# A change to a kernel

A Trainium2 kernel in raw Bass. Each change is traced through the code before it is run; then its result is given, and at the end why.

## The inputs

From the reference program:

~~~python
D_MODEL = 1024
BATCH = 1
SEQ = 256
DEPTH = 1
HEAD_DIM = 64
N_BRANCHES = 4
BRANCH_WIDTH = D_MODEL // 4
A_HEADS = BRANCH_WIDTH // HEAD_DIM
A_PATTERNS = ((128, 1), (512, 4), (2048, 16))
A_BLOCK = 128
B_HEADS = BRANCH_WIDTH // HEAD_DIM
B_LATENT = D_MODEL // 16
IDX_HEADS = 8
IDX_DIM = 32
TOPK_MAX = 256
TOPK_DIV = 4
Q_BLOCK = 128
C_HEADS = 4
C_KEY_DIM = 32
C_VAL_DIM = BRANCH_WIDTH // C_HEADS
C_GATE_RANK = 16
C_GATE_TAU = 16.0
C_CHUNK = 64
D_HEADS = 4
D_HEAD_SIZE = BRANCH_WIDTH // D_HEADS
D_DECAY_RANK = 16
D_ICLR_RANK = 16
D_GATE_RANK = 32
D_GN_EPS = 64e-5
D_IN_WIDTH = 3 * BRANCH_WIDTH + D_DECAY_RANK + D_ICLR_RANK + D_GATE_RANK
RPB_BUCKETS = 32
RPB_MAX_DIST = 2048
RPB_HEADS = A_HEADS + B_HEADS
MOE_GROUPS = 4
MOE_PER_GROUP = 8
MOE_EXPERTS = MOE_GROUPS * MOE_PER_GROUP
MOE_TOPK = 2
MOE_HIDDEN = 256
DN_ALPHA = (2 * DEPTH) ** 0.25
DN_BETA = (8 * DEPTH) ** -0.25
LN_EPS = 1e-5
IN_WIDTH = sum(w for _, w in IN_SPLITS)
DEPTH_2 = 2
GRID_W = 64
def setup_inputs(seed=0):
    out = dict(first_inputs(seed))
    for name, value in second_inputs(seed + 1).items():
        if name != "x":
            out[name + "_2"] = value
    return out
def setup_inputs(seed=0):
    import zlib
    import numpy as np
    out = dict(_drawn_inputs(seed))
    spreads = {}
    factors = {'b_kv_gain': 5.534,
     'c_a_up': 2.863,
     'c_norm_gain': 4.887,
     'd_w2': 4.626,
     'd_a0': 6.289,
     'd_k_k': 8.0,
     'd_k_a': 4.491,
     'd_gn_w': 6.473,
     'd_gn_b': 8.0,
     'ln_b': 3.063,
     'router_g_bias': 8.0,
     'router_e_bias': 7.97,
     'ctx_2': 5.646,
     'l0_q_gain_2': 8.0,
     'l0_k_gain_2': 8.0,
     'l0_rpb_2': 8.0,
     'l0_ln1_b_2': 2.796,
     'l0_conv_b_2': 8.0,
     'l0_ln2_b_2': 2.796,
     'l1_cq_gain_2': 8.0,
     'l1_ckv_gain_2': 8.0,
     'l1_w_uq_2': 5.625,
     'l1_ln1_b_2': 2.926,
     'l1_conv_b_2': 36.273,
     'l1_ln2_b_2': 2.868}
    for name, (base, spread) in spreads.items():
        noise = np.random.default_rng([zlib.crc32(name.encode()), seed]).standard_normal(out[name].shape)
        drawn = base * np.exp(spread * noise) if base else spread * noise
        out[name] = __import__('jax').numpy.asarray(drawn.astype(out[name].dtype))
    for name, factor in factors.items():
        out[name] = (out[name] * factor).astype(out[name].dtype)
    return out
~~~

## The kernel

This version passes the check below. Parts that the changes do not touch are left out, as marked.

~~~python
import math
from contextlib import ExitStack
import numpy as np
import concourse.bass as bass
from concourse import mybir
F32 = mybir.dt.float32
F32R = mybir.dt.float32r
ALU = mybir.AluOpType
ACT = mybir.ActivationFunctionType
AX = mybir.AxisListType
P = 128
D = 1024
KC = D // P
S = 256
NBANK = 8
RING = 6
SPLIT_RING = 3
BLOCKS = 8
TILE = BLOCKS * P
NP = 3
NEG = -1e30
HEAD_SCALE = 64 ** -0.5
MLA_SCALE = 96 ** -0.5
TAKEN = -3e38
ALPHA1 = 2.0 ** 0.25
ALPHA2 = 4.0 ** 0.25
EXPERTS = 32
FF = 22
HF = FF // 2
ADA = 6 * D
CH = 64
NCH = S // CH
KEEP = 64
W_DECAY = math.exp(-0.5)
IN_NAMES = (("a_q", 256), ("a_k", 256), ("a_v", 256), ("b_q", 256), ("b_ckv", 64), ("b_iq", 256), ("b_ik", 32),
            ("b_iw", 8), ("c_q", 128), ("c_k", 128), ("c_v", 256), ("c_a", 16), ("c_g", 256), ("d", 832),
            ("gate", 4096))
IN_OFF = {}
# ... lines 39 to 42 left out
IN_BLOCKS = ["iq0", "iq1", "ik", "iw", "ckv", "bq0", "bq1", "small", "dr0", "dr1", "dk0", "dk1", "dv0", "dv1",
             "cq", "ck", "cv0", "cv1", "cg0", "cg1", "aq0", "aq1", "ak0", "ak1", "av0", "av1"]
R_W, R_A, R_G, R_C = 0, 32, 64, 96
def stream_plan():
    order = [("in", 26), ("ada0", ADA // 128), ("ada1", ADA // 128), ("merge", 40), ("out", 8)]
    order += [("moe", 6 * EXPERTS)]
    order += [("l0in", 18), ("l0out", 8), ("l0upA", 24), ("l0downA", HF), ("l0upB", 20), ("l0downB", HF)]
    order += [("l1in", 9), ("l1uq", 12), ("l1ukv", 4), ("l1out", 8), ("l1upA", 24), ("l1downA", HF), ("l1upB", 20),
              ("l1downB", HF)]
    first, at = {}, 0
    for name, n in order:
        first[name] = at
        at += n
    return first, at, dict(order)
SPLIT = ("in", "ada0", "ada1", "merge", "out", "moe", "l0in", "l0out", "l0upA", "l0downA", "l0upB", "l0downB", "l1in", "l1uq", "l1out", "l1upA", "l1downA", "l1upB", "l1downB")
UP_A = HF + 1
def moe_tiles():
    tiles = []
    for e in range(EXPERTS):
        tiles += [("gate", e), ("up", e)]
        if e:
            tiles.append(("down", e - 1))
    return tiles + [("down", EXPERTS - 1)]
def columns(items):
    at, out = 0, {}
    for name, n in items:
        out[name] = (at, n)
        at += n
    return out, at
CONST_ITEMS = [("ident", 128), ("ones", 128), ("blockones", 128), ("zeros", 128), ("rot", 128),
# ... lines 73 to 75 left out
PARAM_ITEMS = [("kv_gain", 1), ("c_a_bias", 1), ("c_norm_gain", 2), ("d_mu", 7), ("d_w0", 2), ("d_a0", 2),
# ... lines 77 to 84 left out
CONST, NCONST = columns(CONST_ITEMS)
PARAM, NPARAM = columns(PARAM_ITEMS)
def build(nc, wall, consts, params, xin, ctxin, rpb_pad, out, upto=99):
# ... lines 88 to 93 left out
    def run_end(t):
        while t < n_tiles and (t in split_at) == ((t - 1) in split_at or t == 0):
            t += 1
        return t
    with ExitStack() as ctx:
        def sb(name, shape, dtype=F32):
            return ctx.enter_context(nc.sbuf_tensor(name, shape, dtype))
        def as_f32r(name, cols):
            return nc.alloc_sbuf_tensor_at(name, [P, cols], F32R, offset=nc.sbuf_base - 4 * cols)
        sems = {}
        def sem(name):
            if name not in sems:
                sems[name] = ctx.enter_context(nc.semaphore(name))
            return sems[name]
# ... lines 108 to 112 left out
        XC = sb("XC", [P, KC, 2 * S])
        XCR = nc.alloc_sbuf_tensor_at("XC_f32r", [P, KC, 2 * S], F32R, offset=nc.sbuf_base - 4 * KC * 2 * S)
        x_hi = XCR[:, :, S:2 * S]
        BIG = sb("BIG", [P, 3 * 4096])
        BIGR = as_f32r("BIG_f32r", 3 * 4096)
        lnst = sb("lnst", [P, 3, 512])
        lnst_f32r = as_f32r("lnst_f32r", 1536)
        MOD = sb("MOD", [P, 2, 48, 2])
        SC1 = sb("SC1", [P, 2, 2, 8, 2])
        SV = sb("SV", [P, 96])
        arena_n = 17472
        AR = sb("AR", [P, arena_n])
        ARR = as_f32r("AR_f32r", arena_n)
        ada_mat = sb("ada_mat", [P, 2, P])
        ps = [ctx.enter_context(nc.psum_tensor(f"bank{b}", [P, 512], F32))[:, :] for b in range(NBANK)]
        def c_(name):
            o, n = CONST[name]
            return con[:, o:o + n]
        def p_(name):
            o, n = PARAM[name]
            return par[:, o:o + n]
        class Arena:
            def __init__(self, region, size, start=0, region_f32r=None):
                self.region, self.size, self.at, self.region_f32r = region, size, start, region_f32r
            def take_f32r(self, *shape):
                return self.take(*shape, region=self.region_f32r)
            def take(self, *shape, region=None):
                n = int(np.prod(shape))
                a = (self.region if region is None else region)[:, self.at:self.at + n]
                self.at += n
                assert self.at <= self.size, (self.at, self.size)
                if len(shape) == 1:
                    return a
                names = "abcde"[:len(shape)]
                return a.rearrange(f"p ({' '.join(names)}) -> p {' '.join(names)}",
                                   **{k: v for k, v in zip(names[1:], shape[1:])})
        Z = BIG[:, 0:4096]
        SQ = BIG[:, 4096:8192]
        HB = BIG[:, 8192:12288]
        X1 = XC[:, :, 0:S]
        a1 = Arena(AR, arena_n, 0, ARR)
        F = {}
# ... lines 155 to 165 left out
        DZ = {n: a1.take(2, S) for n in ("w", "a", "g")}
# ... lines 167 to 182 left out
        C = {n: cC.take(S) for n in ("zb", "ab", "ln", "la", "cum", "ec", "en", "ed", "qd", "ki", "kd")}
# ... lines 184 to 190 left out
        DD = {n: bD.take(2, S) for n in ("lw", "cum", "cm1", "e1", "e2", "e3", "kk", "kp", "b", "Bh", "Kh", "t")}
# ... lines 192 to 197 left out
        U = {n: dU.take(8, CH) for n in ("N", "A", "GRB", "GAK", "GRK", "Vt", "Bt", "Kt")}
# ... lines 199 to 213 left out
        ys_hi, ys_lo = [BIGR[:, o:o + 2048].rearrange("p (n k t) -> p n k t", n=4, k=2) for o in (0, 2048)]
        def ln_bufs(n):
            z = Z[:, 0:KC * n].rearrange("p (k t) -> p k t", k=KC)
            sq = SQ[:, 0:KC * n].rearrange("p (k t) -> p k t", k=KC)
            return z, sq
# ... lines 219 to 227 left out
        def in_split(n):
            return [BIGR[:, o:o + KC * n].rearrange("p (k t) -> p k t", k=KC) for o in (8192, 4096)]
# ... lines 230 to 266 left out
        scr_t5 = nc.dram_tensor("t5_rows", [8, P, 512], F32, kind="Internal").ap()
        scr_na = nc.dram_tensor("na_rows", [8, CH, 896], F32, kind="Internal").ap()
        scr_ada = nc.dram_tensor("ada_results", [2, 4, ADA], F32, kind="Internal").ap()
        scr_gate = nc.dram_tensor("gate_rows", [EXPERTS, S], F32, kind="Internal").ap()
        bank_ready = [sem(f"bank_ready{b}") for b in range(NBANK)]
# ... lines 272 to 277 left out
        def spec(q, k, v, o, bias=None, nk=S):
            return dict(q=q, k=k, v=v, o=o, bias=bias, nk=nk)
# ... lines 280 to 310 left out
        def att_order(st, n):
            for i in range(n + NP):
                if st == "att3" and i % 2 == 0 and i < n:
                    yield ("kT", i // 2)
                if i < n:
                    yield (st, "S", i)
                if 0 <= i - NP + 1 < n:
                    yield (st, "T", i - NP + 1)
                if 0 <= i - NP < n:
                    yield (st, "O", i - NP)
        before_ = {"att1": 0, "att2": len(att1), "att3": len(att1) + len(att2)}
        exp_before = {"att1": 0, "att2": len(att1), "att3": len(att1) + 16}
        def nth(which):
            return KC * "abcdef".index(which)
        FAM1 = ["N", "A", "GRB", "GAK", "GRK", "Vt", "Bt", "Kt"]
        FAM2 = ["D2", "D2t", "Z1", "W1", "D4", "D4t", "Z2", "W2", "D8", "D8t", "Z3", "W3", "Pm", "Pt", "P2t", "Y1", "T"]
        plan = []
        def add(*names):
            plan.extend(names)
# ... lines 330 to 375 left out
        job, at, uses = {}, 0, [0] * NBANK
# ... lines 377 to 388 left out
        def bank(eng, name):
            b, use = job[name]
            eng.wait_ge(bank_ready[b], use)
            return ps[b]
        def evacuated(eng, name):
            b, use = job[name]
            eng.wait_ge(bank_free[b], use)
        def frees(ins, name):
            ins.then_inc(bank_free[job[name][0]], 1)
        def bc(ap, n):
            return ap.unsqueeze(1).broadcast_to([ap.shape[0], n, ap.shape[1]])
# ... lines 400 to 429 left out
        def _(gp_):
            gp_.wait_ge(w_ready[3], 16)
            gp_.dma_start(scr_na, bass.AP(rpb_pad.tensor, 0, [[896, 8], [0, CH], [1, 896]])).then_inc(sem("na_rows"), 16)
            gp_.wait_ge(sem("t5_row_ready"), 1)
            for h in range(8):
# ... lines 435 to 437 left out
            for i in range(2):
                src = bass.AP(scr_t5.tensor, 255 - P * i, [[511, P], [P * 512, 8], [1, S]])
                gp_.dma_start(bias1[:, :, i, :], src).then_inc(sem("bias1"), 16)
            for l in range(2):
                for g in range(ADA // 512):
# ... lines 443 to 454 left out
            gp_.wait_ge(sem("gate_rows"), 16)
            gp_.dma_start(gate_bc, bass.AP(scr_gate.tensor, 0, [[0, P], [S, EXPERTS], [1, S]])).then_inc(sem("gate_bc"), 16)
            gp_.wait_ge(sem("na_rows"), 16)
            gp_.wait_ge(sem("moe_hidden"), EXPERTS)
            for h in range(8):
                for i in range(2):
                    for r in range(2):
                        src = bass.AP(scr_na.tensor, h * CH * 896 + (3 - 2 * i - r) * P + 63,
                                      [[895, CH], [P, 4], [1, CH]])
                        dst = na_bias[64 * r:64 * r + 64, h, i, :].rearrange("p (a b) -> p a b", a=4)
                        gp_.dma_start(dst, src).then_inc(sem("na_bias"), 16)
        @block.tensor
        def _(pe):
            state = {"tile": None, "held": 1, "pending": None, "at": 0}
            def open_(name):
                b, use = job[name]
                while plan[state["at"]] in ("MOE", "BANK4"):
                    state["at"] += 1
                assert plan[state["at"]] == name, (plan[state["at"]], name)
                state["at"] += 1
                if use > 1:
                    pe.wait_ge(bank_free[b], use - 1)
                return ps[b]
            def mm(o, lhsT, rhs, start=True, stop=True, done=None, **kw):
                ins = nc.tensor.matmul(o, lhsT, rhs, start=start, stop=stop, **kw)
                note(ins, done)
            def note(ins, done):
                if done is not None:
                    ins.then_inc(bank_ready[job[done][0]], 1)
                elif state["pending"] is not None:
                    ins.then_inc(*state["pending"])
                    state["pending"] = None
            def release():
                if state["held"]:
                    free = w_used if state["tile"] in split_at else w_free
                    more = 0
                    if state["pending"] is not None:
                        assert state["pending"][0] is free
                        more = state["pending"][1]
                    state["pending"] = (free, state["held"] + more)
                    state["held"] = 0
# ... lines 496 to 509 left out
            def hold(stage, n0, n):
                ws = [tile(stage, n0)]
                for q in range(1, n):
                    t = first[stage] + n0 + q
                    if q < n - 1:
                        pe.wait_ge(w_ready[t % RING], 16 * (t // RING + 1))
                    ws.append(ring[:, t % RING, :])
                state["tile"], state["held"] = first[stage] + n0 + n - 1, n
                return ws
            def held_last():
                pe.wait_ge(w_ready[state["tile"] % RING], 16 * (state["tile"] // RING + 1))
            def split_sum(o, a, b_, start, stop, done=None, **kw):
                for n, (l, r) in enumerate(((a[0], b_[1]), (a[1], b_[0]), (a[0], b_[0]))):
                    ins = nc.tensor.matmul(o, l, r, start=start and n == 0, stop=stop and n == 2, **kw)
                    if n == 2 and done is not None:
                        ins.then_inc(done, 1)
                    elif n == 0:
                        note(ins, None)
            def split_product(o, w, blk, x_hi, x_lo, start, stop, done=None, **kw):
                cs = slice(blk * P, (blk + 1) * P)
                split_sum(o, (w[0][:, cs], w[1][:, cs]), (x_hi, x_lo), start, stop, done, **kw)
            def split_linear(name, stage, n0, nk, x, o, each=None):
                for k in range(nk):
                    if each is not None:
                        pe.wait_ge(each[0], each[1] + k + 1)
                    w = tile(stage, (n0 + k) // BLOCKS)
                    split_product(o, w, (n0 + k) % BLOCKS, x[0][:, k, :],
                                  x[1][k] if isinstance(x[1], list) else x[1][:, k, :], k == 0, k == nk - 1,
                                  bank_ready[job[name][0]] if k == nk - 1 else None)
            def wblk(stage, n):
                return tile(stage, n // BLOCKS)[:, (n % BLOCKS) * P:(n % BLOCKS + 1) * P]
            def linear(name, stage, n0, nk, x, o=None, done=True):
                b = open_(name) if o is None else o
                for k in range(nk):
                    mm(b, wblk(stage, n0 + k), x(k), k == 0, k == nk - 1, name if done and k == nk - 1 else None)
            def transpose(o, i, ident, done=None):
                note(nc.tensor.transpose(o, i, ident), done)
            ident = c_("ident")
            def attention(st, specs, before, ukv=None):
                for item in att_order(st, len(specs)):
                    if item[0] == "kT":
# ... lines 551 to 557 left out
                        continue
                    _, what, i = item
                    s = specs[i]
                    b = open_(item)
                    nk = s["nk"]
                    if what == "S":
                        before(i)
                        mm(b[:, 0:nk], s["q"], s["k"], done=item)
                    elif what == "T":
                        pe.wait_ge(sem("att_probs"), before_[st] + i + 1)
                        Pb = att1_P if st == "att1" else att2_P
                        for t in range(nk // P):
                            transpose(b[:, t * P:(t + 1) * P], Pb[:, i % NP, t * P:(t + 1) * P], ident,
                                      item if t == nk // P - 1 else None)
                    else:
                        evacuated(pe, (st, "T", i))
                        PT = att1_PT if st == "att1" else att2_PT
                        r0 = 64 * (s["o"].start_partition() // 64)
                        for t in range(nk // P):
                            mm(b[r0:r0 + 64, 0:P], s["v"][t], PT[:, i % NP, t, :], t == 0, t == nk // P - 1,
                               item if t == nk // P - 1 else None)
            def norm_sums(which, n):
                z, sq = ln_bufs(n)
                release()
                for what, src in (("mean", z), ("var", sq)):
                    b = open_((what, which))
                    for k in range(KC):
                        pe.wait_ge(sem(f"{what}_in"), nth(which) + k + 1)
                        mm(b[:, 0:n], c_("ones"), src[:, k, :], k == 0, k == KC - 1,
                           (what, which) if k == KC - 1 else None)
            for n, name in enumerate(IN_BLOCKS):
                if n == 11:
                    pe.wait_ge(sem("params_in"), 16)
                    pe.wait_ge(sem("consts_in"), 16)
                    b = open_("ckvms")
                    pe.wait_ge(sem("ckv_sq"), 1)
                    mm(b[:, 0:S], c_("blockones"), rel[:, 0, 0, :], done="ckvms")
                if n == 16:
                    b = open_("vb")
                    pe.wait_ge(sem("ckv_normed"), 1)
                    for t in range(2):
                        mm(b[:, t * 256:(t + 1) * 256], F["ckv"][0:64, 0, t * P:(t + 1) * P], p_("w_uv")[0:64, :],
                           done="vb" if t else None)
                if name == "iw":
                    b = open_(("in", n))
                    w = tile("in", n)
                    for t in range(2):
                        ts = slice(t * P, (t + 1) * P)
                        for k in range(KC):
                            cs = slice(k * P, k * P + 8)
                            split_sum(b[:, t * 8:(t + 1) * 8], (x_hi[:, k, ts], x_lo[k][:, ts]), (w[0][:, cs], w[1][:, cs]),
                                      k == 0, k == KC - 1,
                                      bank_ready[job[("in", n)][0]] if t == 1 and k == KC - 1 else None)
                elif name in ("cv0", "av0"):
                    bs = [open_(("in", n + t)) for t in range(2)]
                    for k in range(KC):
                        w = tile("in", n + k // 4)
                        cs = slice((k % 4) * S, (k % 4 + 1) * S)
                        for t in range(2):
                            ts = slice(t * P, (t + 1) * P)
                            split_sum(bs[t][:, 0:S], (x_hi[:, k, ts], x_lo[k][:, ts]), (w[0][:, cs], w[1][:, cs]),
                                      k == 0, k == KC - 1, bank_ready[job[("in", n + t)][0]] if k == KC - 1 else None)
                elif name not in ("cv1", "av1"):
                    split_linear(("in", n), "in", n * KC, KC, (x_hi, x_lo), open_(("in", n))[:, 0:S],
# ... lines 622 to 632 left out
            for l in range(2):
                for g in range(ADA // 1024):
                    bs = [open_(("ada", l, g, q)) for q in range(2)]
                    for k in range(KC):
                        w = tile(f"ada{l}", g * KC + k)
                        for q in range(2):
                            cs = slice(q * 512, (q + 1) * 512)
                            mm(bs[q], cond_st[:, k, :], w[1][:, cs], k == 0, False)
                            mm(bs[q], cond_st[:, k, :], w[0][:, cs], False, k == KC - 1,
                               ("ada", l, g, q) if k == KC - 1 else None)
            pe.wait_ge(sem("small_act"), 4)
# ... lines 644 to 699 left out
            def family(name, f):
                for p in range(2):
                    b = open_((name, p))
                    r = slice(64 * p, 64 * p + 64)
                    for u in range(8):
                        lhsT, rhs = f(r, u)
                        mm(b[r, u * CH:(u + 1) * CH], lhsT, rhs, done=(name, p) if u == 7 else None)
            def tok(x):
                return lambda r, u: x[r, u // NCH, (u % NCH) * CH:(u % NCH + 1) * CH]
            def unit(x):
                return lambda r, u: U[x][r, u, :]
            def pair(a, b2):
                return lambda r, u: (a(r, u), b2(r, u))
# ... lines 713 to 736 left out
            for c in range(NCH):
                def per_pair(what, terms):
                    for p in range(2):
                        b = open_((what, c, p))
                        r = slice(64 * p, 64 * p + 64)
                        for m in range(2):
                            ts = terms(r, m)
                            for n, (l, r_) in enumerate(ts):
                                mm(b[r, m * CH:(m + 1) * CH], l, r_, n == 0, n == len(ts) - 1,
                                   (what, c, p) if m == 1 and n == len(ts) - 1 else None)
# ... lines 747 to 805 left out
            def split_tile(n, r=None, last=False):
                i = split0 + n
                pe.wait_ge(w_split, i + 1 if r is None else r * 12 + (i + 1))
                state["pending"] = (w_used, 1)
                return w_hi[:, i % SPLIT_RING, :], w_lo[:, i % SPLIT_RING, :]
            def hidden(e_par, base, r=None):
                for part in range(2):
                    b = ps[2 * e_par + part]
                    for m in range(2):
                        n = base + 2 * part + m
                        w = split_tile(n, r)
                        if n == 0:
                            state["pending"] = None
                        for k in range(KC):
                            split_product(b[:, m * S:(m + 1) * S], w, k, mx_hi[:, k, :], mx_lo[:, k, :],
                                          k == 0, k == KC - 1,
                                          sem("moe_gate" if part == 0 else "moe_up") if m == 1 and k == KC - 1 else None)
            def down(e_par, base, r=None, last=False):
                for k in range(2):
                    w = split_tile(base + k, r)
                    for m in range(KC):
                        split_product(ps[4 + m // 2][:, (m % 2) * S:(m % 2 + 1) * S], w, m, mh_hi[:, e_par, k, :],
                                      mh_lo[:, e_par, k, :], False, last and k == 1 and m % 2 == 1,
                                      sem("moe_down") if k == 1 and m == KC - 1 else None, skip_group_check=True)
# ... lines 830 to 961 left out
            def before3(i):
                evacuated(pe, ("kT", i // 2))
# ... lines 964 to 976 left out
        def _(act):
            seq = [0]
            chain = sem("act_seq")
            def step(ins, name=None):
                if name is None:
                    seq[0] += 1
                    ins.then_inc(chain, 1)
                    act.wait_ge(chain, seq[0])
                else:
                    counts[name] = counts.get(name, 0) + 1
                    ins.then_inc(sem(name), 1)
                    act.wait_ge(sem(name), counts[name])
            counts = {}
            def tell(ins, name):
                counts[name] = counts.get(name, 0) + 1
                ins.then_inc(sem(name), 1)
            f = nc.scalar.activation
            fed = [0]
            def feed(stage, n):
                t = first[stage] + n
                upto_ = split_at[min(t + SPLIT_RING, run_end(t + 1 if t >= 0 else 1)) - 1] + 1
                for i in range(fed[0], upto_):
                    t = split_order[i]
                    act.wait_ge(w_ready[t % RING], 16 * (t // RING + 1))
                    if i >= SPLIT_RING:
                        act.wait_ge(w_used, i - SPLIT_RING + 1)
                    f(w_hi[:, i % SPLIT_RING, :], ring[:, t % RING, :], ACT.Copy).then_inc(w_high, 1)
                fed[0] = max(fed[0], upto_)
            def attention(st, specs, Pb, PT, L):
                n = len(specs)
                for i in range(n + NP):
                    if i < n:
# ... lines 1009 to 1011 left out
                        if i >= NP:
                            b, use = job[(st, "T", i - NP)]
                            act.wait_ge(bank_ready[b], use)
                        den = SV[:, 8 + i % 4:9 + i % 4]
                        nm = SV[:, i % 4:i % 4 + 1]
# ... lines 1017 to 1023 left out
                    if 0 <= j < n:
                        nk = specs[j]["nk"]
                        if j >= NP:
                            b, use = job[(st, "O", j - NP)]
                            act.wait_ge(bank_ready[b], use)
                        b = bank(act, (st, "T", j))
                        frees(f(PT[:, j % NP, 0:nk // P, :], b[:, 0:nk].rearrange("p (a b) -> p a b", b=P), ACT.Copy),
                              (st, "T", j))
            def layer_norm(which, n, gname, bname, dst, then=None):
                z, sq = ln_bufs(n)
                for k in range(KC):
                    act.wait_ge(sem("centred"), nth(which) + k + 1)
                    tell(f(sq[:, k, :], z[:, k, :], ACT.Square), "var_in")
                act.wait_ge(sem("var_eps"), nth(which) // KC + 1)
                tell(f(lnst[:, 2, 0:n], lnst[:, 1, 0:n], ACT.Sqrt), "ln_std")
                for k in range(KC):
                    act.wait_ge(sem("scaled"), nth(which) + k + 1)
                    tell(f(dst(k), z[:, k, :], ACT.Identity, bias=p_(bname)[:, k:k + 1], scale=p_(gname)[:, k:k + 1]),
                         "ln_out")
                    if then is not None and k >= 2:
                        then(k - 2)
                if then is not None:
                    then(KC - 2)
                    then(KC - 1)
            def h_high(n, which):
                z, _ = ln_bufs(n)
                def chunk(k):
                    act.wait_ge(sem("h_raw"), KC * which + k + 1)
                    tell(f(in_split(n)[0][:, k, :], z[:, k, :], ACT.Copy), "h_high")
                return chunk
# ... lines 1054 to 1105 left out
            def ada_rows_out(t):
                for q in range(2):
                    name = ("ada", t // (ADA // 1024), t % (ADA // 1024), q)
                    n = 2 * t + q
                    if n >= 4:
                        act.wait_ge(sem(f"ada_row_stored{n % 4}"), 16 * (n // 4))
                    frees(f(ada_rows[0:4, n % 4, :], bank(act, name)[0:4, :], ACT.Copy), name)
# ... lines 1113 to 1211 left out
            def highs(c, n, r=None):
                for i in range(c, c + n):
                    need = 16 * ((moe0 + i) // RING + 1)
                    act.wait_ge(w_ready[(moe0 + i) % RING], need if r is None else r * (16 * 12 // RING) + need)
                    q = split0 + i
                    if q >= SPLIT_RING:
                        act.wait_ge(w_used, q - SPLIT_RING + 1 if r is None else r * 12 + (q - SPLIT_RING + 1))
                    f(w_hi[:, q % SPLIT_RING, :], ring[:, (moe0 + i) % RING, :], ACT.Copy).then_inc(w_high, 1)
# ... lines 1220 to 1232 left out
            def silu(par_, n):
                act.wait_ge(sem("moe_gate"), n + 1)
                f(m_sg[:, par_, :, :], ps[2 * par_].rearrange("p (a b) -> p a b", a=2), ACT.Silu)\
                    .then_inc(sem("moe_silu"), 1)
            def hidden_high(par_, n):
                act.wait_ge(sem("moe_raw"), n + 1)
                if not isinstance(n, int) or n >= 2:
                    act.wait_ge(sem("moe_down"), n - 1)
                f(mh_hi[:, par_, :, :], m_t[:, par_, :, :], ACT.Copy).then_inc(sem("moe_high"), 1)
            def expert(par_, n, c, r=None, last=False):
                hidden_high(1 - par_, n - 1)
                if c > 4:
                    highs(c + 2, 2, r)
                silu(par_, n)
                highs(c + 4, 2 if last else 4, r)
# ... lines 1248 to 1290 left out
            def y_high(st, per, y, hi):
                for k in range(KC):
                    evacuated(act, (st, "O", per * (k + 1) - 1))
                    tell(f(hi[:, k, :], y[:, k, :], ACT.Copy), "y_high")
# ... lines 1295 to 1318 left out
                def hidden_high(j):
                    act.wait_ge(sem("ff_raw"), l * FF + j + 1)
                    tell(f(u_hi[:, j % HF, 0:n], u_raw[:, j % 2, 0:n], ACT.Copy), "ff_high")
# ... lines 1322 to 1384 left out
        def _(dve):
# ... lines 1386 to 1388 left out
            V = nc.vector
            fed = [0]
            def low(i, t, r_need):
                dve.wait_ge(w_high, r_need)
                V.tensor_tensor(w_lo[:, i % SPLIT_RING, :], ring[:, t % RING, :],
                                w_hi[:, i % SPLIT_RING, :].bitcast(F32), ALU.subtract).then_inc(w_split, 1)
            def feed(stage, n):
                t = first[stage] + n
                upto_ = split_at[min(t + SPLIT_RING, run_end(t + 1 if t >= 0 else 1)) - 1] + 1
                for i in range(fed[0], upto_):
                    low(i, split_order[i], i + 1)
                fed[0] = max(fed[0], upto_)
            def rest(o, x, high):
                return V.tensor_tensor(o, x, high.bitcast(F32), ALU.subtract)
            def step(ins, name=None):
                if name is None:
                    seq[0] += 1
                    ins.then_inc(chain, 1)
                    dve.wait_ge(chain, seq[0])
                else:
                    counts[name] = counts.get(name, 0) + 1
                    ins.then_inc(sem(name), 1)
                    dve.wait_ge(sem(name), counts[name])
            def tell(ins, name):
                counts[name] = counts.get(name, 0) + 1
                ins.then_inc(sem(name), 1)
            def attention(st, specs, Pb, L):
                n = len(specs)
                for i in range(n + NP + 1):
                    if st == "att3" and i % 2 == 0 and i < n:
                        h = i // 2
                        b = bank(dve, ("kT", h))
                        if h >= 2:
                            dve.wait_ge(bank_ready[job[(st, "S", i - 3)][0]], job[(st, "S", i - 3)][1])
                        frees(V.tensor_copy(kT1[0:64, h % 2, :], b[0:64, :]), ("kT", h))
                    if i < n:
                        s = specs[i]
                        nk = s["nk"]
                        b = bank(dve, (st, "S", i))
                        nm = SV[:, i % 4:i % 4 + 1]
                        if s["bias"] is not None:
                            if i >= 3 and counts_exp(specs, i - 3):
# ... lines 1431 to 1436 left out
                            evacuated(dve, (st, "S", i))
                            tell(V.tensor_reduce(nm, L[:, i % 3, 0:nk], AX.X, ALU.max, negate=True), "att_negmax")
                        else:
                            tell(V.tensor_reduce(nm, b[:, 0:nk], AX.X, ALU.max, negate=True), "att_negmax")
                    j = i - 1
                    if 0 <= j < n:
                        s = specs[j]
                        if s["bias"] is not None:
                            dve.wait_ge(sem("att_exp"), exp_before[st] + counts_exp(specs, j))
                        else:
                            evacuated(dve, (st, "S", j))
                        rd = SV[:, 12 + j % 4:13 + j % 4]
                        tell(V.reciprocal(rd, SV[:, 8 + j % 4:9 + j % 4]), "att_recip")
                    j = i - NP - 1
                    if 0 <= j < n:
                        o = specs[j]["o"]
                        r0 = 64 * (o.start_partition() // 64)
                        frees(V.tensor_copy(o, bank(dve, (st, "O", j))[r0:r0 + 64, 0:P]), (st, "O", j))
                    j = i - 1
                    if 0 <= j < n:
                        s = specs[j]
                        dve.wait_ge(sem("att_recip"), counts["att_recip"])
                        tell(V.tensor_scalar(Pb[:, j % NP, 0:s["nk"]], Pb[:, j % NP, 0:s["nk"]], rd, None, ALU.mult),
                             "att_probs")
            def counts_exp(specs, i):
                return sum(s["bias"] is not None for s in specs[:i + 1])
            def layer_norm(which, n, eps, then=None):
                z, sq = ln_bufs(n)
                b = bank(dve, ("mean", which))
                frees(V.tensor_scalar(lnst[:, 0, 0:n], b[:, 0:n], -1.0 / D, None, ALU.mult), ("mean", which))
                evacuated(dve, ("mean", which))
                for k in range(KC):
                    tell(V.tensor_tensor(z[:, k, :], z[:, k, :], lnst[:, 0, 0:n], ALU.add), "centred")
                b = bank(dve, ("var", which))
                ins = V.tensor_scalar(lnst[:, 1, 0:n], b[:, 0:n], 1.0 / D, eps, ALU.mult, ALU.add)
                frees(ins, ("var", which))
                evacuated(dve, ("var", which))
                step(V.tensor_copy(SV[0:1, 44:45], lnst[0:1, 1, 0:1]), "var_eps")
                dve.wait_ge(sem("ln_std"), nth(which) // KC + 1)
                step(V.reciprocal(lnst[:, 2, 0:n], lnst[:, 2, 0:n]))
                dve.wait_ge(sem("centred"), nth(which) + KC)
                for k in range(KC):
                    tell(V.tensor_tensor(z[:, k, :], z[:, k, :], lnst[:, 2, 0:n], ALU.mult), "scaled")
                    if then is not None and k:
                        then(k - 1)
                if then is not None:
                    then(KC - 1)
                    then(KC)
# ... lines 1485 to 1502 left out
            evacuated(dve, "ckvms")
            step(V.tensor_copy(SV[0:1, 46:47], rel[0:1, 0, 0, 0:1]), "ckv_ms")
            dve.wait_ge(sem("ckv_rms"), 1)
            step(V.reciprocal(rel[:, 0, 1, :], rel[:, 0, 1, :]))
# ... lines 1507 to 1517 left out
            evacuated(dve, "t5")
            step(V.tensor_copy(SV[0:1, 45:46], rows8[0:1, 0:1]), "t5_row_ready")
            evacuated(dve, ("in", 3))
            for i in range(2):
# ... lines 1522 to 1708 left out
            for i in (12, 13, 14, 15, 8, 9, 10, 11, 0, 1, 2, 3, 4, 5, 6, 7):
                evacuated(dve, ("att1", "O", i))
            step(V.tensor_copy(SV[0:1, 52:53], ysT[0:1, 0, 0, 0:1]), "ys_ready")
            step(V.tensor_copy(SV[0:1, 53:54], ysT[0:1, 1, 0, 0:1]), "ys_ready")
            if upto <= 3:
                return
            for l in range(2):
# ... lines 1716 to 1721 left out
                for q, g in enumerate((8, 32)):
                    step(V.tensor_scalar(SC1[:, l, q, :, :], MOD[:, l, g:g + 8, :], 1.0, None, ALU.add), "mods")
            z, _ = ln_bufs(S)
            def merged_low(m):
                dve.wait_ge(sem("merged_high"), m + 1)
                tell(rest(mg_lo[:, m, :], mergedT[:, m, :], mg_hi[:, m, :]), "merged_split")
# ... lines 1728 to 1737 left out
                feed("merge", m * 5 + 4)
                for half in range(2):
                    b = bank(dve, ("br", m, half)).rearrange(flat2, a=2)
                    frees(V.tensor_tensor(tmpm[:, m % 2, half, :, :], b, gates[:, m % 2, 2 * half:2 * half + 2, :],
                                          ALU.mult), ("br", m, half))
                for half in range(2):
                    evacuated(dve, ("br", m, half))
                step(V.tensor_tensor(tmpm[:, m % 2, 0, :, :], tmpm[:, m % 2, 0, :, :], tmpm[:, m % 2, 1, :, :], ALU.add),
                     "gates_used")
                step(V.tensor_tensor(mergedT[:, m, :], tmpm[:, m % 2, 0, 0, :], tmpm[:, m % 2, 0, 1, :], ALU.add),
                     "merged")
            merged_low(KC - 1)
            for m in range(KC):
                feed("out", m)
                b = bank(dve, ("out1", m))
                frees(V.scalar_tensor_tensor(z[:, m, :], X1[:, m, :], ALPHA1, b[:, 0:S], ALU.mult, ALU.add),
                      ("out1", m))
                evacuated(dve, ("out1", m))
                step(V.tensor_copy(SV[0:1, 54:55], z[0:1, m, 0:1]), "mean_in")
            layer_norm("a", S, 1e-5)
            def first_max(t, vals, m, eq, incl, oh, w):
                step(V.tensor_scalar(eq, vals, m, None, ALU.is_equal))
                step(V.tensor_tensor_scan(incl, c_("scan_ones")[:, 0:w], eq, 0.0, ALU.mult, ALU.max))
                step(V.tensor_copy(oh[:, 0:1], incl[:, 0:1]))
                step(V.tensor_tensor(oh[:, 1:w], incl[:, 1:w], incl[:, 0:w - 1], ALU.subtract))
            feed("moe", 0)
            for k in range(KC):
                dve.wait_ge(sem("x_high"), k + 1)
                tell(rest(mx_lo[:, k, :], X1[:, k, :], mx_hi[:, k, :]), "x_split")
            def lows(c, n, r=None):
                for i in range(c, c + n):
                    q = split0 + i
                    low(q, moe0 + i, q + 1 if r is None else r * 12 + (q + 1))
            for t in range(2):
                if t:
                    lows(3, 1)
                def sv(n):
                    return SV[:, n + t:n + t + 1]
                b = bank(dve, ("rt", t))
                frees(V.tensor_tensor(lg[:, t, :], b[:, 0:36], p_("router_bias"), ALU.add), ("rt", t))
# ... lines 1778 to 1780 left out
                R = [rt[:, t, n, :] for n in range(12)]
# ... lines 1782 to 1802 left out
            def gated_hidden(par_, n):
                dve.wait_ge(sem("moe_silu"), n + 1)
                V.tensor_tensor(m_t[:, par_, :, :], m_sg[:, par_, :, :], gate_of(n), ALU.mult)\
                    .then_inc(sem("moe_gated"), 1)
            def raw_hidden(par_, n):
                dve.wait_ge(sem("moe_gated"), n + 1)
                dve.wait_ge(sem("moe_up"), n + 1)
                V.tensor_tensor(m_t[:, par_, :, :], m_t[:, par_, :, :],
                                ps[2 * par_ + 1].rearrange("p (a b) -> p a b", a=2), ALU.mult)\
                    .then_inc(sem("moe_raw"), 1)
            def hidden_low(par_, n):
                dve.wait_ge(sem("moe_high"), n + 1)
                rest(mh_lo[:, par_, :, :], m_t[:, par_, :, :], mh_hi[:, par_, :, :]).then_inc(sem("moe_hidden"), 1)
            def gate_of(e):
                rows = gate_bc[:, e:e + 1, :] if isinstance(e, int) else gate_bc[:, bass.ds(e, 1), :]
                return rows.broadcast_to([P, 2, S])
            def expert(par_, n, c, r=None, last=False):
                hidden_low(1 - par_, n - 1)
                if c > 4:
                    lows(c + 2, 2, r)
                gated_hidden(par_, n)
                lows(c + 4, 2, r)
                raw_hidden(par_, n)
                if not last:
                    lows(c + 6, 2, r)
            lows(4, 4)
            dve.wait_ge(sem("gate_bc"), 16)
            gated_hidden(0, 0)
            raw_hidden(0, 0)
            for e in (1, 2):
                expert(e % 2, e, 6 * e - 2)
            with dve.Fori(0, (EXPERTS - 4) // 2) as r:
                for s in range(2):
                    expert((1 + s) % 2, r * 2 + (3 + s), 16 + 6 * s, r)
            e = EXPERTS - 1
            expert(1, e, 6 * e - 2, last=True)
            hidden_low(1, e)
            lows(6 * EXPERTS - 2, 2)
            fed[0] = split0 + 6 * EXPERTS
            dve.wait_ge(sem("moe_down"), EXPERTS)
            for m in range(KC):
                step(V.scalar_tensor_tensor(z[:, m, :], X1[:, m, :], ALPHA1, ps[4 + m // 2][:, (m % 2) * S:(m % 2 + 1) * S],
                                            ALU.mult, ALU.add), "z_written")
                step(V.tensor_copy(SV[0:1, 54:55], z[0:1, m, 0:1]), "mean_in")
            feed("l0in", 0)
            layer_norm("b", S, 1e-5)
            def modulate(l, q, n, which):
                before = KC * (2 * l + q)
                hi, lo = in_split(n)
                zz, _ = ln_bufs(n)
                def chunk(k):
                    if k < KC:
                        dve.wait_ge(sem("ln_out"), nth(which) + (min(2 * k + 2, KC) if which == "b" else k + 1))
                        for s in range(n // S):
                            ss = slice(s * S, (s + 1) * S)
                            ins = V.tensor_scalar(zz[:, k, ss], XC[:, k, ss], SC1[:, l, q, k, s:s + 1],
                                                  MOD[:, l, 24 * q + k, s:s + 1], ALU.mult, ALU.add)
                        tell(ins, "h_raw")
                    if k:
                        dve.wait_ge(sem("h_high"), before + k)
                        tell(rest(lo[:, k - 1, :], zz[:, k - 1, :], hi[:, k - 1, :]), "h_split")
                return chunk
            if upto <= 5:
# ... lines 1866 to 1876 left out
            for m in range(5):
                b = bank(dve, ("qms", m))
                frees(V.tensor_scalar(tq[:, m, :], b[:, :], 1.0 / 64, 1e-6, ALU.mult, ALU.add), ("qms", m))
                evacuated(dve, ("qms", m))
                step(V.tensor_copy(SV[0:1, 55:56], tq[0:1, m, 0:1]), "q0_ms")
            feed("l0in", 8)
            for m in range(5):
# ... lines 1884 to 1897 left out
            def y_low(y, hi, lo, before):
                for k in range(KC):
                    dve.wait_ge(sem("y_high"), before + k + 1)
                    tell(rest(lo[:, k, :], y[:, k, :], hi[:, k, :]), "y_split")
            def residual(name, n, stage=None):
                zz, _ = ln_bufs(n)
                for m in range(KC):
                    if stage is not None:
                        feed(stage, (m * HF + HF - 1) // BLOCKS)
                    else:
                        feed(name(m)[0], m)
                    evacuated(dve, name(m))
                    part = lnst[:, m % 2, 0:n]
                    if stage is not None and stage[-1] == "B":
                        step(V.tensor_tensor(zz[:, m, :], zz[:, m, :], part, ALU.add), "z_written")
                    else:
                        step(V.scalar_tensor_tensor(zz[:, m, :], XC[:, m, 0:n], ALPHA2, part, ALU.mult, ALU.add),
                             "z_written")
                    if stage is None or stage[-1] == "B":
                        step(V.tensor_copy(SV[0:1, 54:55], zz[0:1, m, 0:1]), "mean_in")
            y_low(yT0, y0_hi, y0_lo, 0)
            residual(lambda m: ("l0out", m), 512)
            feed("l0upA", 0)
            layer_norm("c", 512, 1e-6, modulate(0, 1, 512, "c"))
            def ffn(l, n):
                ns = n // S
                cw = p_(f"l{l}conv").rearrange("p (w j) -> p w j", w=3)
                cb = p_(f"l{l}convb")
                step(V.memset(gp[:, :, :, :], 0.0), "pad_zero")
                raw, split = 0, 0
                for half, part in enumerate("AB"):
                    chunks = range(UP_A) if half == 0 else range(UP_A, FF)
                    for j in chunks:
                        feed(f"l{l}up{part}", 2 * (j - chunks[0]))
                        evacuated(dve, (f"l{l}g", j))
                        if j >= 2:
                            dve.wait_ge(sem("ff_silu"), l * FF + j - 1)
                        g = gp[:, j % 2, 0:ns, :]
# ... lines 1936 to 1952 left out
            def hidden(l, j, n):
                dve.wait_ge(sem("ff_silu"), l * FF + j + 1)
                if j >= 2:
                    dve.wait_ge(sem("ff_split"), l * FF + j - 1)
                b = bank(dve, (f"l{l}v", j))
                ins = V.tensor_tensor(u_raw[:, j % 2, 0:n], sg_[:, j % 2, 0:n], b[:, 0:n], ALU.mult)
                frees(ins, (f"l{l}v", j))
                evacuated(dve, (f"l{l}v", j))
                step(V.tensor_copy(SV[0:1, 56:57], u_raw[0:1, j % 2, 0:1]), "ff_raw")
            def hidden_low(l, j, n):
                dve.wait_ge(sem("ff_high"), l * FF + j + 1)
                tell(rest(u_lo[:, j % HF, 0:n], u_raw[:, j % 2, 0:n], u_hi[:, j % HF, 0:n]), "ff_split")
# ... lines 1965 to 1970 left out
            b = bank(dve, "cqms")
            frees(V.tensor_scalar(lnst[:, 0, 0:S], b[:, 0:S], 1.0 / 768, 1e-6, ALU.mult, ALU.add), "cqms")
            b = bank(dve, "ckvms1")
            frees(V.tensor_scalar(lnst[:, 1, :], b[:, :], 1.0 / 256, 1e-6, ALU.mult, ALU.add), "ckvms1")
# ... lines 1975 to 2014 left out
            for k in range(KC):
                dve.wait_ge(sem("ln_out"), nth("f") + k + 1)
                step(V.tensor_copy(SV[0:1, 58:59], X1[0:1, k, 0:1]), "result_chunks")
def shape_constants():
    c = np.zeros((P, NCONST), np.float32)
    def put(name, a, rows=P):
        o, n = CONST[name]
        c[:rows, o:o + n] = a
# ... lines 2023 to 2032 left out
    def rope(dim):
        inv = (np.float32(10000.0) ** (-np.arange(0, dim // 2, 2, dtype=np.float32) / np.float32(dim // 2)))
        ang = np.concatenate([(pos // 64)[:, None].astype(np.float32) * inv,
                              (pos % 64)[:, None].astype(np.float32) * inv], -1).astype(np.float32)
        return np.repeat(np.cos(ang), 2, 1).T, np.repeat(np.sin(ang), 2, 1).T
    co, si = rope(64)
    put("cos64", np.tile(co, (2, 1)))
    put("sin64", np.tile(si, (2, 1)))
# ... lines 2041 to 2063 left out
    put("na_mask", np.tile(np.where(inside, 0.0, NEG), (2, 4)))
    i, j = np.arange(64)[:, None], np.arange(64)[None, :]
    put("upper", np.tile(i < j, (2, 1)))
    put("upper_incl", np.tile(i <= j, (2, 1)))
    put("lower", np.tile(i > j, (2, 1)))
    put("diag16", np.tile(i // 16 == j // 16, (2, 1)))
    put("eye64", np.tile(i == j, (2, 1)))
# ... lines 2071 to 2075 left out
def lay_out(v):
    f32 = np.float32
    def blocks(w, order="mk"):
        kk, mm = w.shape
        b = w.reshape(kk // P, P, mm // P, P)
        b = b.transpose(2, 0, 1, 3) if order == "mk" else b.transpose(0, 2, 1, 3)
        return b.reshape(-1, P, P)
    def tiles(bl):
        n = -(-len(bl) // BLOCKS)
        if len(bl) < n * BLOCKS:
            bl = np.concatenate([bl, np.zeros((n * BLOCKS - len(bl), P, P), f32)])
        return bl.reshape(n, BLOCKS, P, P).transpose(0, 2, 1, 3).reshape(n, P, TILE)
    wi = v["w_in"][0]
    def cols(name, a=0, b=None):
        o = IN_OFF[name]
        return wi[:, o + a:o + (b if b is not None else dict(IN_NAMES)[name])]
# ... lines 2092 to 2098 left out
    w1 = np.concatenate([cols("b_iq"), np.tile(cols("b_ik"), (1, 4)), iwp, np.tile(cols("b_ckv"), (1, 2)),
# ... lines 2100 to 2124 left out
    def ff(l):
        up = tiles(blocks(v[f"l{l}_w_up_2"]).reshape(2, FF, KC, P, P).transpose(1, 0, 2, 3, 4).reshape(-1, P, P))
        down = v[f"l{l}_w_down_2"]
        return [up[:2 * UP_A], tiles(blocks(down[:HF * P])), up[2 * UP_A:], tiles(blocks(down[HF * P:]))]
# ... lines 2129 to 2137 left out
    for which in (1, 0):
# ... lines 2139 to 2144 left out
    def put(name, a, r0=0):
        o, n = PARAM[name]
        a = np.asarray(a, f32)
        par[r0:r0 + a.shape[0], o:o + a.shape[1]] = a
    def col(a):
        return np.asarray(a, f32).reshape(-1, P).T
    put("kv_gain", np.tile(v["b_kv_gain"][0], 2)[:, None])
# ... lines 2152 to 2171 left out
    put("q_gain", np.tile(v["l0_q_gain_2"], 2)[:, None])
    put("k_gain", np.tile(v["l0_k_gain_2"], 2)[:, None])
# ... lines 2174 to 2183 left out
    put("router_bias", np.tile(np.concatenate([v["router_g_bias"][0], v["router_e_bias"][0]])[None], (P, 1)))
# ... lines 2185 to 2195 left out
def kernel(**inputs):
    import concourse.bacc as bacc
    from concourse.bass_utils import run_bass_kernel_spmd
    nc = bacc.Bacc("TRN2", target_bir_lowering=False, num_devices=1)
    arrays = {k: np.ascontiguousarray(a) for k, a in lay_out({k: np.asarray(a) for k, a in inputs.items()}).items()}
    aps = [nc.dram_tensor(k, a.shape, F32, kind="ExternalInput").ap() for k, a in arrays.items()]
    out = nc.dram_tensor("out", [KC, P, S], F32, kind="ExternalOutput").ap()
    build(nc, *aps, out)
    r = run_bass_kernel_spmd(nc, [arrays], core_ids=[0])
    return np.ascontiguousarray(r.results[0]["out"].reshape(D, S).T[None])
~~~

## The check

Each version is built for the chip and then run in the instruction-level simulator with its race detector on. The run must end, and the outputs must be finite and agree with the reference within bounds. A version can fail by a data race, a semaphore race, a deadlock, NaN or inf, wrong values, a read of memory that it has not written, or a refusal by the build. The simulator fills memory that was never written with NaN and refuses most reads of bytes that still belong to an earlier tile. The race detector takes semaphore waits and drains, with what follows from them, as order. Queue order serves between TensorE's matmuls and transposes, except in the row-tile case below; on another engine it does not order a compute instruction's write after an earlier compute instruction's read, whatever the distance. It also counts as data races, when nothing orders them, two engines on one PSUM bank and 32-partition quadrant, reads included; two matmuls from different row tiles of one tiling mode into one bank and quadrant; and two Pool instructions in which different Q7 cores both read or both write the same 16 partitions, the cores being counted from each operand's start partition. A wait on an engine's compute instruction covers its earlier compute instructions. Most reads of SBUF or PSUM bytes last written under another tensor's name are refused, padding included.

## Change 1, to the kernel above

~~~diff
--- before.py
+++ after.py
@@ -577,14 +577,16 @@
                             mm(b[r0:r0 + 64, 0:P], s["v"][t], PT[:, i % NP, t, :], t == 0, t == nk // P - 1,
                                item if t == nk // P - 1 else None)
             def norm_sums(which, n):
-                z, sq = ln_bufs(n)
+                _, sq = ln_bufs(n)
                 release()
-                for what, src in (("mean", z), ("var", sq)):
-                    b = open_((what, which))
-                    for k in range(KC):
-                        pe.wait_ge(sem(f"{what}_in"), nth(which) + k + 1)
-                        mm(b[:, 0:n], c_("ones"), src[:, k, :], k == 0, k == KC - 1,
-                           (what, which) if k == KC - 1 else None)
+                b = open_(("mean", which))
+                pe.wait_ge(sem("mean_in"), nth(which) // KC + 1)
+                ins = nc.tensor.matmul(b[:, 0:n], c_("ones"), lnst[:, 2, 0:n], start=True, stop=True)
+                ins.then_inc(bank_ready[job[("mean", which)][0]], 1)
+                b = open_(("var", which))
+                for k in range(KC):
+                    pe.wait_ge(sem("var_in"), nth(which) + k + 1)
+                    mm(b[:, 0:n], c_("ones"), sq[:, k, :], k == 0, k == KC - 1, ("var", which) if k == KC - 1 else None)
             for n, name in enumerate(IN_BLOCKS):
                 if n == 11:
                     pe.wait_ge(sem("params_in"), 16)
@@ -1460,6 +1462,11 @@
                              "att_probs")
             def counts_exp(specs, i):
                 return sum(s["bias"] is not None for s in specs[:i + 1])
+            def add_chunk(z, m, n):
+                total = lnst[:, 2, 0:n]
+                if m:
+                    step(V.tensor_tensor(total, total if m > 1 else z[:, 0, :], z[:, m, :], ALU.add),
+                         "mean_in" if m == KC - 1 else None)
             def layer_norm(which, n, eps, then=None):
                 z, sq = ln_bufs(n)
                 b = bank(dve, ("mean", which))
@@ -1753,7 +1760,7 @@
                 frees(V.scalar_tensor_tensor(z[:, m, :], X1[:, m, :], ALPHA1, b[:, 0:S], ALU.mult, ALU.add),
                       ("out1", m))
                 evacuated(dve, ("out1", m))
-                step(V.tensor_copy(SV[0:1, 54:55], z[0:1, m, 0:1]), "mean_in")
+                add_chunk(z, m, S)
             layer_norm("a", S, 1e-5)
             def first_max(t, vals, m, eq, incl, oh, w):
                 step(V.tensor_scalar(eq, vals, m, None, ALU.is_equal))
@@ -1843,7 +1850,7 @@
             for m in range(KC):
                 step(V.scalar_tensor_tensor(z[:, m, :], X1[:, m, :], ALPHA1, ps[4 + m // 2][:, (m % 2) * S:(m % 2 + 1) * S],
                                             ALU.mult, ALU.add), "z_written")
-                step(V.tensor_copy(SV[0:1, 54:55], z[0:1, m, 0:1]), "mean_in")
+                add_chunk(z, m, S)
             feed("l0in", 0)
             layer_norm("b", S, 1e-5)
             def modulate(l, q, n, which):
@@ -1914,7 +1921,7 @@
                         step(V.scalar_tensor_tensor(zz[:, m, :], XC[:, m, 0:n], ALPHA2, part, ALU.mult, ALU.add),
                              "z_written")
                     if stage is None or stage[-1] == "B":
-                        step(V.tensor_copy(SV[0:1, 54:55], zz[0:1, m, 0:1]), "mean_in")
+                        add_chunk(zz, m, n)
             y_low(yT0, y0_hi, y0_lo, 0)
             residual(lambda m: ("l0out", m), 512)
             feed("l0upA", 0)
~~~

### Trace

1. The diff, in order.
   - Hunk 1 rewrites `norm_sums`. The eight mean matmuls over `z` become one matmul over `lnst[:, 2, 0:n]`, issued directly with its own `then_inc`. The wait on `mean_in` becomes `nth(which) // KC + 1`. The var loop keeps `mm`.
   - Hunk 2 adds `add_chunk` on VectorE: a running sum into `lnst[:, 2, 0:n]`, with `mean_in` raised once per norm, at m = 7.
   - Hunks 3, 4 and 5 replace the per-chunk `SV` copy that raised `mean_in` with `add_chunk`, in out1 (norm a), after the MoE (norm b) and in `residual` (norms c to f).

2. Values of the sum. m=0 does nothing. m=1 writes total = z[0]+z[1]. m=2 writes total + z[2], and so on to m=7, giving all eight chunks. The ones matmul then sums over partitions. DVE scales by `-1.0 / D`, as before. The result is the same mean up to fp32 rounding.

3. Counts of `mean_in`. Norm a raises it to 1, b to 2, and f to 6. `nth("a") // 8 + 1` = 1 and `nth("f") // 8 + 1` = 6. The DVE `step` raises and waits on the same `counts` entry. For `residual`, stage A skips the call and stage B makes it, so each norm counts once. Apart from that `step`, no printed line outside `norm_sums` waits on `mean_in`. These counts agree.

4. Who else touches `lnst[:, 2]`?
   - In `residual`, `part` is `lnst[:, m % 2, 0:n]`, slots 0 and 1 only.
   - ACT's Sqrt writes slot 2 after `var_eps`. DVE raises that only after `bank(dve, ("mean", which))`, so the PE read of the total has ended.
   - The previous norm's `scaled` multiplies read slot 2 on DVE. Many DVE `step` waits stand between them and the next m=1 write, and a wait covers earlier instructions of its engine.
   - Bytes are written and read under the name `lnst`, and every first read follows the m=1 write.
   - Operands: fp32 SBUF inputs for VectorE; fp32 stationary and moving operands for TensorE, at most 512 columns, into one bank. All legal.

5. In-place order on z. `add_chunk` reads z[m] after `evacuated` (out1) or after the `z_written` step. Its own step is waited on before `centred` rewrites z. In `total + z[m]`, each earlier write of total was waited on through the chain. Closed by `dve.wait_ge(chain, seq[0])`.

6. The removed `mm` carried something besides the mean. `release()` sets `state["pending"] = (free, state["held"] + more)`. That increment goes out only in `note`, on the next matmul with `done` None: `ins.then_inc(*state["pending"])`. Before the change, the mean loop's k=0 matmul had `done=None`, so the weight tile's release left with it, needing only `mean_in`. The new mean matmul calls `nc.tensor.matmul` directly and never calls `note`. Pending therefore survives to the var loop's k=0 `mm`. The increment is not lost, but it now follows `pe.wait_ge(sem("var_in"), nth(which) + 1)`. Does anything before `var_in` need it?

7. Norm a. Let T be the split index of the last `out` tile. DVE's `feed("out", 7)` has t+3 as its bound, so it feeds up to index T+2. ACT's wait for i=T+2 is `w_used >= i - SPLIT_RING + 1` = T, which covers tiles 0..T-1. Tile T-1's release leaves with tile T's first matmul. On DVE, `feed("moe", 0)` stands after `layer_norm("a", ...)`, so it does not block. ACT's position for that feed is left out. Norm a closes on the DVE side.

8. Norm b. DVE runs `feed("l0in", 0)` before `layer_norm("b", S, 1e-5)`. Let L be the split index of the last MoE tile, so `fed[0] = split0 + 6 * EXPERTS` = L+1. Stage l0in has 18 tiles, all in `SPLIT`, and begins right after moe, so `upto_` = L+4. The feed handles i = L+1, L+2 and L+3. For i = L+3, DVE's `low` waits `w_high >= L+4`. ACT produces that only after `w_used >= L+1`, i.e. tile L itself released. `split_tile` puts its pending on the first matmul of the next tile, so tile L's own release has to come after its `down`. The bookkeeping lines after the MoE on PE are left out, so norm c is taken as well.

9. Norm c. `residual(lambda m: ("l0out", m), 512)` is followed by `feed("l0upA", 0)`, then `layer_norm("c", ...)`. l0out has 8 tiles and l0upA follows at once in the order; both are in `SPLIT`. Let T be the index of l0out tile 7. `feed("l0out", 7)` covered up to T+2. `feed("l0upA", 0)` has t one tile further and covers T+3. ACT's copy into `w_hi` for i = T+3 needs `w_used >= T+1`, so tile T must be released. `release()` in `norm_sums("c", 512)` is the printed place where the held tile becomes pending, and the mean matmul skips it.

10. The cycle, followed round:
    - DVE waits in `low` on `w_high` for T+3, before `layer_norm("c")`.
    - ACT's copy waits on `w_used >= T+1`.
    - That increment rides PE's first var matmul, behind `var_in`.
    - `var_in` comes from ACT's Square, which waits on `centred`.
    - `centred` is raised by DVE inside `layer_norm`, after the feed.

    Could a bigger ring or another slot help? `w_hi` has `SPLIT_RING = 3` slots, and T+3 reuses T's slot, so no. Could another noted matmul come between? In `norm_sums`, nothing stands between `release()` and the var loop except the direct matmul. Before the change, the mean k=0 matmul needed only chunk 0 of z and cut this cycle.

11. The same shape holds at norm b, if the MoE's last tile is held in the usual way: the feed stands before the norm and the third split slot is needed. It would be met there first. Either place stops the kernel with the same symptom, and no schedule avoids it because all the waits are explicit.

12. Weighing. Sums, counts, operand rules and the reuse of `lnst[:, 2]` all close. The deferred weight-tile release makes DVE, ACT and PE wait in a ring at norm b or, at the latest, norm c, before any output is stored. The forecast is a deadlock; races or wrong values are not expected to be reached first.

Verdict before the run: it deadlocks (chance of passing: 5 in 100).

### Result

The version deadlocked.

~~~text
DeadlockException: Deadlock detected!
simulate(): machine quiescent with 61 timeline(s) still parked — deadlock:
  core 0 I-12148: parked on SemWait { wait: SyncWait { sync_type: semaphore, id: 125, ant_name: Some("split_tiles_used"), wait_mode: sem_ge_imm, wait_value: Some(362), wait_reg: None }, receive_overhead_ns: 8 }
  core 0 I-15804: parked on SemWait { wait: SyncWait { sync_type: semaphore, id: 123, ant_name: Some("weight_high_parts"), wait_mode: sem_ge_imm, wait_value: Some(365), wait_reg: None }, receive_overhead_ns: 7 }
[cut]
~~~

## Trying a fix

Steps 6, 8 and 11 found it, at norm b: the MoE's last tile has split index 361, so copy 364 waits for `split_tiles_used` 362 and DVE's `low` for `weight_high_parts` 365. The message is cut. A noted matmul must carry the release before `var_in`.

~~~diff
--- before.py
+++ after.py
@@ -582,6 +582,6 @@
                 b = open_(("mean", which))
                 pe.wait_ge(sem("mean_in"), nth(which) // KC + 1)
-                ins = nc.tensor.matmul(b[:, 0:n], c_("ones"), lnst[:, 2, 0:n], start=True, stop=True)
-                ins.then_inc(bank_ready[job[("mean", which)][0]], 1)
+                mm(b[:, 0:n // 2], c_("ones"), lnst[:, 2, 0:n // 2])
+                mm(b[:, n // 2:n], c_("ones"), lnst[:, 2, n // 2:n], done=("mean", which))
                 b = open_(("var", which))
                 for k in range(KC):
~~~

The first half's `mm` has no `done`, so it carries the pending release after `mean_in`, which DVE raises before the blocking feed. The second half raises `bank_ready` once. The halves use disjoint columns and each is one complete matmul, as in `vb`, so the second start harms no sum. The release still needs all eight chunks, but feeds inside `residual` need only the preceding tile's release. Uses of `lnst` slot 2 in left-out lines remain the main risk. Chance of passing: 85 in 100.

The patched version passed the check.

The pass confirms that carrying the release on a noted matmul clears the stop at norm b; the patched version was not run on a chip. It cures the fault and adds no wait. It gives up the single mean matmul for two halves, and the release still needs all eight chunks, where the original at norm c needed only the first. One `norm_sums` serves the norms, so no second place needs mending. Left-out uses of `lnst` slot 2 raised no error.

## Why change 1 failed

The deciding rule is in the code: `release()` in `norm_sums` only stores the increment in `state["pending"]`, and in the printed lines only `note` attaches it to a matmul. In the original kernel the mean loop's first `mm` had `done=None` and carried it ahead of `var_in`. How the last MoE tile becomes held is not printed, and the message is cut before it shows where PE is parked, but both printed wait values fit. A chip would hang too, since every wait in the ring is an explicit semaphore wait and the Trainium skill's page "Debugging Trainium Hangs" names unsatisfiable waits as a cause.

The trace in hindsight. The forecast before the first run was right. Step 6 decided it by following `pending` past the direct matmul; steps 8 and 10 give the wait numbers and the ring. Step 8 leaned on left-out PE lines for how the last MoE tile is held; the result settles that its release was still missing at norm b. Step 7 left ACT's side of norm a open; the program got past it. The ring at norm c in step 9 was not reached in the failing version, and the patched version removes it by the same `mm`.

To carry over. When a matmul issued through a helper is replaced by a direct call, check what else the helper attaches, such as a deferred slot release, and whether the next instruction that carries it waits on an engine that needs that slot first.
